# A change to a kernel

A Trainium2 kernel in raw Bass. Each change is traced through the code before it is run; then its result is given, and at the end why.

## The inputs

From the reference program:

~~~python
D_MODEL = 1024
BATCH = 1
SEQ = 256
DEPTH = 1
CHUNK = 64
N_MEM = 256
EPS = 1e-6
NEG_INF = -1e30
N_NORMS = 6
BRANCH_DIM = D_MODEL // 2
N_BRANCH = 3
HEAD_DIM = 64
A_Q_HEADS = BRANCH_DIM // HEAD_DIM
A_KV_HEADS = 2
A_GROUP = A_Q_HEADS // A_KV_HEADS
A_Q_DIM = A_Q_HEADS * HEAD_DIM
A_KV_DIM = A_KV_HEADS * HEAD_DIM
WINDOW = 128
WINDOW_CHUNKS = WINDOW // CHUNK
ATT_BLOCK = 128
SGU_CHUNK = 128
SGU_GROUPS = 4
SGU_DIM = BRANCH_DIM
SGU_GROUP_DIM = SGU_DIM // SGU_GROUPS
POOL_WINDOWS = (2, 4, 8, 16)
POOL_GROUPS = 4
POOL_DIM = BRANCH_DIM
POOL_GROUP_DIM = POOL_DIM // POOL_GROUPS
IN_SIZES = (A_Q_DIM, A_KV_DIM, A_KV_DIM, SGU_DIM, SGU_DIM, POOL_DIM, N_BRANCH * D_MODEL)
IN_DIM = A_Q_DIM + 2 * A_KV_DIM + 2 * SGU_DIM + POOL_DIM + N_BRANCH * D_MODEL
MEM_HEADS = 4
MEM_HEAD_DIM = 128
MEM_DIM = MEM_HEADS * MEM_HEAD_DIM
D_FF = 4 * D_MODEL
DEPTH_2 = 2
N_A = DEPTH_2 // 2
N_B = DEPTH_2 - N_A
N_HEADS = D_MODEL // HEAD_DIM
N_META = 16
BLOCK = 128
CONV_WIDTH = 3
def setup_inputs(seed=0):
    out = dict(first_inputs(seed))
    for name, value in second_inputs(seed + 1).items():
        if name != "x":
            out[name + "_2"] = value
    return out
def setup_inputs(seed=0):
    import zlib
    import numpy as np
    out = dict(_drawn_inputs(seed))
    spreads = {}
    factors = {'attn_sinks': 8.0,
     'norm_mix_g_2': 5.196,
     'norm_ffn_g_2': 4.959,
     'ffn_conv_b_2': 8.0,
     'rw_w1_2': 8.0,
     'rw_w2_2': 8.0,
     'rw_a0_2': 4.356,
     'rw_a1_2': 4.645,
     'rw_a2_2': 4.725,
     'rw_lnx_g_2': 64.0,
     'rw_lnx_b_2': 64.0,
     'kv_norm_g_2': 26.658,
     'final_norm_g_2': 8.082}
    for name, (base, spread) in spreads.items():
        noise = np.random.default_rng([zlib.crc32(name.encode()), seed]).standard_normal(out[name].shape)
        drawn = base * np.exp(spread * noise) if base else spread * noise
        out[name] = __import__('jax').numpy.asarray(drawn.astype(out[name].dtype))
    for name, factor in factors.items():
        out[name] = (out[name] * factor).astype(out[name].dtype)
    return out
~~~

## The kernel

This version passes the check below. Parts that the changes do not touch are left out, as marked.

~~~python
from contextlib import ExitStack
from dataclasses import dataclass
import numpy as np
import concourse.bass as bass
from concourse import mybir
ALU = mybir.AluOpType
ACT = mybir.ActivationFunctionType
F32 = mybir.dt.float32
AX_X = mybir.AxisListType.X
P = 128
D = 1024
KT = D // P
S = 256
META = 16
L = S + META
RING = 8
BLK = 8 * P
EPS = 1e-6
GN_EPS = 64e-5
NEG = -1e30
GB = 4
# ... lines 22 to 32 left out
FIRST = {}
_n = 0
for _name, _count in STREAM:
    FIRST[_name] = _n
# ... lines 37 to 46 left out
N_COLS = _n
CH = 64
LEVELS = (2, 4, 8, 16, 32)
NC = 5
def shape_constants():
# ... lines 52 to 54 left out
    parts = {
# ... lines 56 to 62 left out
        "causal0": np.concatenate([(h < t) & (t < META), (h <= t) & (t < META)], axis=1),
        "pairs": (h // 2 == t // 2) & (h > t),
        "pairs0": (h // 2 == t // 2) & (h > t) & (h < META),
        "ident64": h == t,
        "scan": np.tile(((np.arange(L) != 0) & (np.arange(L) % CH != META)).astype(np.float32), (P, 1)),
    }
    c2 = np.arange(2 * P)[None, :]
# ... lines 70 to 75 stand in the diff
    back[:16] = heads.transpose(2, 1, 0)
    parts["from_head"] = back.reshape(P, KT * P)
    parts["strict_neg"] = np.where(r < c, 0.0, NEG)
    parts["meta_rows"] = np.repeat(h < META, 8, axis=1)
    t = np.arange(16) + 1
    parts["inv_cnt"] = np.tile(np.concatenate([1.0 / np.minimum(t, w) for w in (2, 4, 8, 16)]), (P, 1))
    at, n = {}, 0
    for k, v in parts.items():
# ... lines 84 to 86 left out
CONSTS, CONST_AT = shape_constants()
class Chain:
    def __init__(self, eng, sem):
        self.eng, self.sem, self.n, self.loop = eng, sem, 0, None
    def __call__(self, ins):
        ins.then_inc(self.sem, 1)
        self.n += 1
        self.eng.wait_ge(self.sem, self.n if self.loop is None else self.loop * self.per + self.n)
# ... lines 95 to 99 left out
class Marks:
    def __init__(self, sem, names):
        self.sem, self.names, self.next = sem, names.split(), 0
    def reach(self, ins, name):
        assert self.names[self.next % len(self.names)] == name, (self.names[self.next], name)
        self.next += 1
        ins.then_inc(self.sem, 1)
    def wait(self, eng, name, it=None):
        n = self.names.index(name) + 1
        eng.wait_ge(self.sem, n if it is None else it * len(self.names) + n)
class Steps:
    def __init__(self, sem, steps):
        self.sem, self.at, n = sem, {}, 0
        for step in steps.split():
            name, count = step.split(":")
            self.at[name], n = n, n + int(count)
    def wait(self, eng, name, n=1):
        eng.wait_ge(self.sem, self.at[name] + n)
# ... lines 118 to 139 left out
        self.t, self.width, self.at = tensor, width, 0
# ... lines 141 to 152 left out
def program(nc, stream, x_t, mem_t, meta_t, cols_d, consts_d, sinks_d, ws_t, b_sp, w_pool,
            w1_d, a1_d, g1_d, w2_d, a2_d, g2_d, out_t):
    with ExitStack() as ctx:
        def sem(name):
            return ctx.enter_context(nc.semaphore(name))
        ring = ctx.enter_context(nc.sbuf_tensor("ring", [P, RING, BLK], F32))
# ... lines 159 to 161 left out
        small = ctx.enter_context(nc.sbuf_tensor("small", [P, 64], F32))
        rs = ctx.enter_context(nc.sbuf_tensor("rs", [P, L], F32))
        width = (212863 // 4) - (RING * BLK + CONSTS.shape[1] + N_COLS + KT * L + 64 + L) - 16
        width -= width % 8
        arena = ctx.enter_context(nc.sbuf_tensor("arena", [P, width], F32))
        ps = ctx.enter_context(nc.psum_tensor("ps", [P, 8, 512], F32))
        def const(name, rows=P):
            a, b = CONST_AT[name]
            return consts[0:rows, a:b]
        def col(name, k, rows=P):
            return cols[0:rows, COLS[name] + k:COLS[name] + k + 1]
        def col_wide(name, k, n, t):
            a = COLS[name] + k
            return cols[:, a:a + n].unsqueeze(2).to_broadcast([P, n, t])
        def over(a, n):
            return a.unsqueeze(1).to_broadcast([P, n, a.shape[1]])
        ident = const("ident")
# ... lines 179 to 196 left out
        lora_at = one.at
# ... lines 198 to 229 left out
        used = sem("blocks_used")
# ... lines 231 to 234 left out
        ev = {}
# ... lines 236 to 277 left out
        def product_at(y, i, p, more=1):
            bank, at = y.place[p]
# ... lines 280 to 285 left out
        def arrived(eng, b, it=None):
            v = 16 * (b // RING + 1)
            eng.wait_ge(landed[b % RING], v if it is None else it * 16 + v)
# ... lines 289 to 291 left out
        kkn, r_y = ar[:, 0], ar[:, 1]
        bb, k2 = bk[:, 0], bk[:, 1]
        vv, gg = two.take(KT, L), two.take(KT, L)
        lw_at = two.at
        lw = two.take(KT, L)
        s16a, s16b = two.take(L), two.take(L)
# ... lines 298 to 301 left out
        tw, ta, tg0, tg1 = two.take(L), two.take(L), two.take(L), two.take(L)
# ... lines 303 to 308 left out
        xm = [two.take(KT, L) for _ in range(3)]
# ... lines 310 to 314 left out
        en = two.take(KT, L)
# ... lines 316 to 377 left out
        four = Space(arena, width)
        ZW = L + (L - P) + META
# ... lines 380 to 382 left out
        assert four.at <= KT * L * 2 + 4 * L + F2 * L
        ZC = [0, L, L + L - P]
        for name in ("upq", "rw_r", "rw_k", "rw_v", "lora", "exp_kk", "exp_rk", "rw_o", "ffa_up", "ffa_down",
# ... lines 386 to 396 stand in the diff
            return t0, META if c == 0 else CH
        def levels_of(c):
            return LEVELS[:3] if c == 0 else LEVELS
# ... lines 400 to 402 left out
        u_ready, t_added = [sem(f"inv_u{i}") for i in range(2)], [sem(f"inv_added{i}") for i in range(2)]
        def past(c, more):
            return sum(len(levels_of(d)) + more for d in range(c % 2, c, 2))
# ... lines 406 to 410 left out
        o_ready, o_copied = sem("chunk_out"), sem("chunk_out_copied")
# ... lines 412 to 420 left out
        def take_wait(eng):
            eng.sem_inc(passed, 1)
        def gps(n, w=L):
            return ps[:, n, 0:w]
        def second_sync(sp):
            for i in range(4):
                sp.wait_ge(final, i + 1)
# ... lines 428 to 433 stand in the diff
                if k_mix > 1:
                    pe.wait_ge(mixed, k_mix)
                for k in range(KT):
                    if k_mix == 1 and k % 2 == 0:
                        pe.wait_ge(mix_part, k // 2 + 1)
                    last = mm(ps[0:m1 - m0, bank, 0:L], w[:, k, m0:m1], buf[:, k, :], k == 0, k == KT - 1)
                if mark:
                    pe2.reach(last, mark)
            lora_in(xm[0], w1s, 0, 64, 4, "w1", 1)
            lora_in(xm[1], a1s, 0, 64, 5, "a1", 2)
            pe.wait_ge(rooted, 9)
            lora_in(xm[2], g1s, 0, P, 6, None, 3)
            lora_in(xm[2], g1s, P, 160, 7, "g1", 3)
            pe.sem_inc(ev["rw_r"], GB)
            pe.sem_inc(ev["rw_k"], GB)
# ... lines 449 to 454 stand in the diff
                    j = j0 + n
                    pe.wait_ge(ev["lora"], j + 1)
                    o = gps(4 + j % GB)
                    last = mm(o, w[0:src.shape[0], n * P:(n + 1) * P], src, True, w_b is None)
                    if w_b is not None:
                        last = mm(o, w_b[0:32, n * P:(n + 1) * P], src_b, False, True)
                    last.then_inc(lora_mm, 1)
            act2m.wait(pe, "tg1")
            lora_out(w2s, tw[0:64, :], 0)
            pe.wait_ge(ev["rw_r"], GB + 8)
# ... lines 465 to 480 stand in the diff
            dve2.wait(pe, "kk_sq")
            to_heads(xx, 0, "kk_sum")
            lora_out(g2s, tg0[:, :], 16, g2t, tg1[0:32, :])
            pe.wait_ge(mixed, 6)
            dve2.wait(pe, "kk_inv")
# ... lines 486 to 513 stand in the diff
                mm(gps(bank), const("mean"), sqb[:, 0, :], True, False)
                pe.wait_ge(res_sq, 8 * i + 8)
                mm(gps(bank), const("mean"), sqb[:, 7, :], False, True).then_inc(summed, 1)
            def ffn(name, i, before):
                up, down = name + "_up", name + "_down"
                pe.sem_inc(ev[up], GB)
                pe.wait_ge(ev[before], GB + 6)
                tiles(up, FIRST[up], 2 * F2, hf, L, norm=lambda k: pe.wait_ge(res_scaled, 8 * i + k + 1),
# ... lines 522 to 527 left out
            pe.sem_inc(ev["sb_k"], GB)
            pe.wait_ge(ev["ffa_down"], 6)
            tiles("sb_k", FIRST["sb_k"], 2, hf, L, bank0=4, norm=lambda k: pe.wait_ge(res_scaled, 8 + k + 1),
# ... lines 531 to 534 left out
            pe.sem_inc(ev["sb_v"], GB)
            seven_products(pe, mm, "sb_v", lambda: pe.wait_ge(ev["sb_k"], GB + 8))
            pe.wait_ge(ev["sb_v"], GB + 6)
            pe.sem_inc(ev["sb_q"], GB)
# ... lines 539 to 547 left out
        def seven_products(pe, mm, name, second=None):
# ... lines 549 to 553 left out
            for i in range(y.i0, y.n):
# ... lines 555 to 558 left out
                for g, n in enumerate(y.groups):
                    b, done = y.block(i, g), 4 * y.group(i, g)
# ... lines 561 to 568 left out
                    for p in ORDER:
                        if p in (6, 7, 3):
                            pe.wait_ge(w_summed, done + {6: 2, 7: 3, 3: 4}[p])
                        bank = y.place[p][0]
# ... lines 573 to 585 left out
        def weight_sums(dve, tt, name, i, g):
            y = SEVEN[name]
            b, done = y.block(i, g), 4 * y.group(i, g)
# ... lines 589 to 600 left out
        def x_sums(link, tt, name, at=slice(None)):
# ... lines 602 to 607 left out
        def seven_vector(dve, tt, name, quads, then=None):
# ... lines 609 to 618 left out
        def chunk_tensor(pe, mm):
# ... lines 620 to 635 left out
            def slope(c):
                bank = 2 * (c % 2)
# ... lines 638 to 723 left out
            def answer(c):
# ... lines 725 to 730 left out
                for q in range(KT):
                    for p in range(2):
                        last = mm(ps[HALF[p], 5, q * CH:q * CH + w], uv[c % 2][:, q, p, :],
                                  gram[c][:, q, p, CH:CH + w], True, c == 0)
                    if c:
                        for p in range(2):
                            r = HALF[p]
# ... lines 738 to 743 stand in the diff
            grams(1)
            flip(0)
            flip(1)
# ... lines 747 to 810 left out
            solve(3)
            grow_y(4, 32)
            gain(3)
# ... lines 814 to 823 stand in the diff
            with eng.Fori(0, 2) as it:
                turn(2, it)
                turn(3, it)
            for t in range(6, 10):
                turn(t, None)
        def unit(eng, s, u, it):
            if u >= 0:
                eng.wait_ge(s, u + 1 if it is None else it * 2 + (u + 1))
# ... lines 832 to 873 left out
        def load_lora(act):
            for dst, src in ((w1s, w1_d), (a1s, a1_d), (g1s, g1_d), (w2s[0:64, :], w2_d), (a2s[0:64, :], a2_d),
                             (g2s, g2_d[0:P, :]), (g2t[0:32, :], g2_d[P:160, :])):
                act.dma_start(dst, src).then_inc(ld_l, 16)
        def second_scalar(act, link, f, root, squares_of_res):
            cp = nc.scalar.copy
            squares_of_res(xm[0], res, res_up, 0)
            root(6, L, which=9)
            pe2.wait(act, "w1")
            act2m.reach(f(tw[0:64, :], ps[0:64, 4, 0:L], ACT.Tanh), "tw")
            pe2.wait(act, "a1")
            act2m.reach(cp(ta[0:64, :], ps[0:64, 5, 0:L]), "ta")
# ... lines 886 to 891 stand in the diff
                    f(ep, cum, ACT.Exp).then_inc(decays_up, 1)
                    f(en, cum, ACT.Exp, scale=-1.0).then_inc(decays_up, 1)
                    f(epre, epre, ACT.Exp).then_inc(decays_up, 1)
                if j == 16:
                    dve2.wait(act, "kk_floor")
                    act2m.reach(f(s16a[0:16, :], s16a[0:16, :], ACT.Sqrt), "kk_root")
                act.wait_ge(lora_mm, j + 1)
                n, src = j % 8, gps(4 + j % GB)
                if j < 8:
                    ins = f(lw[:, n, :], src, ACT.Sigmoid, bias=col("w0", n))
                elif j < 16:
                    ins = f(bb[:, n, :], src, ACT.Sigmoid, bias=col("a0", n))
                else:
                    ins = cp(gg[:, n, :], src)
                ins.then_inc(ev["lora"], 1)
            for j in range(8):
# ... lines 908 to 919 stand in the diff
            root(7, L, which=11)
            for name in ("sb_k", "sb_v", "sb_q"):
                for i in range(SEVEN[name].i0, 4):
# ... lines 923 to 925 left out
            ffn_scalar(act, f, root, "ffb", 1, 12)
            residual_scalar(act, f, "ffb_down", ("fin_g", 0), seven=0)
            root(4, L, which=13)
        def residual_scalar(act, f, name, gain, seven):
            for j in range(KT):
# ... lines 931 to 933 left out
                f(sqb[:, j, :], res[:, j, :], ACT.Square).then_inc(res_sq, 1)
                f(hf[:, j, :], res[:, j, :], ACT.Copy, scale=col(gain[0], gain[1] + j)).then_inc(res_scaled, 1)
# ... lines 936 to 958 left out
        def chunk_scalar(act):
            f, cp = nc.scalar.activation, nc.scalar.copy
            def turn(c):
                if c < NC - 1:
# ... lines 963 to 965 left out
                    for p in range(2):
                        src = ps[:, 6 + p, :].rearrange("p (q j) -> p q j", q=KT)
                        if c:
                            ins = cp(low[c % 2][:, :, p, :], src)
                        else:
                            ins = f(low[0][:, :, p, :], src, ACT.Copy, scale=const("meta_rows")[:, 0:1])
                        ins.then_inc(low_copied, 1)
                act.wait_ge(turned, 2 * c + 2 if c < NC - 1 else 2 * c + 1)
                if c >= 2:
                    act.wait_ge(o_ready, c - 1)
                for p in range(2):
                    s_ = HALF[1 - p]
                    cp(uv[c % 2][s_, :, p, :], ps[s_, 5, :].rearrange("p (q j) -> p q j", q=KT)).then_inc(v_copied, 1)
            def keys(c):
# ... lines 980 to 984 left out
                cp(akv[c % 2], ps[:, 6, :].rearrange("p (q j) -> p q j", q=KT)).then_inc(akv_copied, 1)
            def upper(c):
                act.wait_ge(uu_ready, c + 1)
                cp(uv[c % 2][HALF[1], :, 1, :], ps[HALF[1], 4, :].rearrange("p (q j) -> p q j", q=KT)
                   ).then_inc(u_upper, 1)
            def answer(c):
                t0, w = span_of(c)
# ... lines 992 to 1002 stand in the diff
                unit(act, k_vt, u, it)
                unit(act, k_o, u - 2, it)
                nc.scalar.copy(vk2[:, b], ps[:, 7, 0:3 * P].rearrange("p (a b) -> p a b", a=3)).then_inc(k_vk, 1)
                unit(act, k_z, u, it)
                f(ee[b], ps[:, 2 * b:2 * b + 2, 0:ZW], ACT.Abs, scale=0.125).then_inc(k_abs, 1)
                unit(act, k_abs, u, it)
                f(ee[b], ee[b], ACT.Exp, scale=-1.0).then_inc(k_exp, 1)
                unit(act, k_exp, u, it)
                f(ee[b], ee[b], ACT.Ln, bias=one_c).then_inc(k_ln, 1)
            if 1 <= t <= 8:
                u, b = t - 1, (t - 1) % 2
                unit(act, k_arg, u, it)
# ... lines 1015 to 1020 stand in the diff
            link(tt(hn, res[:], col_wide("mix_g", 0, KT, L), ALU.mult))
            normed_to(hn, 9, L, 4)
            dve.wait_ge(normed, 2)
            for i in range(4):
                c = slice(2 * i, 2 * i + 2)
                link(tt(xx[:, c, :], hnp[:, c, 0:L], hn[:, c, :], ALU.subtract))
                for k in (2 * i, 2 * i + 1):
                    last = stt(out=xm[0][:, k, :], in0=xx[:, k, :], scalar=col("rw_mix", 8 + k), in1=hn[:, k, :],
                               op0=ALU.mult, op1=ALU.add)
                last.then_inc(mix_part, 1)
            dve.sem_inc(mixed, 1)
            for j, (which, buf) in enumerate(((4, 1), (5, 2), (0, 0), (2, 1), (3, 2)), 1):
                if j >= 3:
                    pe2.wait(dve, ("w1", "a1", "g1")[j - 3])
# ... lines 1035 to 1037 left out
                last.then_inc(mixed, 1)
            dve.wait_ge(mixed, 6)
            take("rw_r", FIRST["rw_r"], 8, r_y, L)
            dve.wait_ge(ev["lora"], GB + 8)
            link(ts(lw, lw, -float(np.exp(-0.5)), None, ALU.mult))
            for q in range(KT):
                ins = v.tensor_tensor_scan(cum[:, q, :], const("scan"), lw[:, q, :], 0.0, ALU.mult, ALU.add)
            link(ins)
            tt(epre, cum, lw, ALU.subtract).then_inc(decays_summed, 1)
# ... lines 1047 to 1050 left out
            pe2.wait(dve, "kk_sum")
            dve2.reach(ts(s16a[0:16, :], ps[0:16, 0, 0:L], 1e-24, None, ALU.max), "kk_floor")
            act2m.wait(dve, "kk_root")
            dve2.reach(v.reciprocal(s16a[0:16, :], s16a[0:16, :]), "kk_inv")
            dve.wait_ge(ev["lora"], GB + 16)
            link(stt(out=hnp[:, :, 0:L], in0=bb, scalar=-1.0, in1=col_wide("k_a", 0, KT, L), op0=ALU.add,
                     op1=ALU.mult))
# ... lines 1058 to 1073 stand in the diff
            stt(out=kkn, in0=kkn, scalar=-1.0, in1=epre, op0=ALU.mult, op1=ALU.mult)
# ... lines 1075 to 1102 stand in the diff
                    tt(res[:, j, :], res[:, j, :], gps(j % GB), ALU.add).then_inc(ev[name], 1)
            def quads_to_res(name, i, which, queries=False):
                y = SEVEN[name]
                q = QUADS[name][i % 2]
# ... lines 1107 to 1127 left out
                dve.wait_ge(used, y.block(i + 1))
# ... lines 1129 to 1139 left out
            def quads_scaled(name, i, dst):
# ... lines 1141 to 1145 left out
                dve.wait_ge(used, y.block(i + 1))
                dve.wait_ge(p1_kept, y.pair(i) + 1)
                link(tt(u2, p1, product_at(y, i, 6), ALU.add))
                tt(quarters[:, 2, :], p1, product_at(y, i, 2), ALU.add)
                link(tt(uv, two(7), over(u2, 2), ALU.add))
                tt(quarters[:, 0:4:3, :], uv, two(4), ALU.add)
# ... lines 1152 to 1158 stand in the diff
            seven_vector(dve, tt, "rw_o", lambda i: quads_to_res("rw_o", i, 0))
            inverse_root(10, L)
            ffn_vector(dve, link, tt, stt, "ffa", 0)
# ... lines 1162 to 1166 left out
            for j in range(2):
                dve.wait_ge(used, FIRST["sb_k"] + j + 1)
                tt(kT[:, j, :], gps(4 + j), rs[:, 0:L], ALU.mult).then_inc(ev["sb_k"], 1)
# ... lines 1170 to 1187 left out
            for i in range(4):
                part = hf[:, 2 * i:2 * i + 2, META:L]
                tt(part, part, over(rs[:, META:L], 2), ALU.mult).then_inc(final, 1)
        def ffn_vector(dve, link, tt, stt, name, layer):
# ... lines 1192 to 1194 left out
            def pair(m, it=None):
                add = (lambda x: x) if it is None else (lambda x: it * 8 + x)
                addp = (lambda x: x) if it is None else (lambda x: it * 4 + x)
                for s in (2 * m, 2 * m + 1):
                    dve.wait_ge(used, add(b + s + 1))
                    tt(uu[:, s % 4, :], gps(s % GB), rs[:, 0:L], ALU.mult).then_inc(ev[name + "_up"], 1)
                for s in (2 * m, 2 * m + 1):
                    dve.wait_ge(ffc, add(layer * 2 * F2 + s + 1))
                    for back, tap in ((1, 1), (2, 0)):
# ... lines 1204 to 1206 left out
                        ins = stt(out=c, in0=uu[:, s % 4, 0:L - back], scalar=w, in1=c, op0=ALU.mult,
# ... lines 1208 to 1210 left out
                        else:
                            ins.then_inc(conv_done, 1)
                dve.wait_ge(conv_done, add(layer * 2 * F2 + 2 * m + 2))
                dve.wait_ge(ffs, addp(layer * F2 + m + 1))
                dst = act2[:, m, :] if it is None else act2[:, bass.ds(it * 4 + m, 1), :]
                tt(dst, cu[:, (2 * m) % 4, :], cu[:, (2 * m + 1) % 4, :], ALU.mult).then_inc(ffm, 1)
# ... lines 1217 to 1222 left out
                link.leave(5)
            weight_sums(dve, tt, name + "_down", 0, 0)
            for m in (20, 21):
# ... lines 1226 to 1232 stand in the diff
            def grams(c):
                for hq in range(2):
                    dve.wait_ge(gram_ready, 2 * c + hq + 1)
                    for p in range(2):
                        tt(gram[c][:, 4 * hq:4 * hq + 4, p, :],
                           ps[:, 4 + 2 * hq + p, :].rearrange("p (q j) -> p q j", q=4),
                           over(const("causal" if c else "causal0"), 4), ALU.mult).then_inc(gram_masked, 1)
            def slope(c):
                dve.wait_ge(slope_ready, c + 1)
                if c >= 2:
                    dve.wait_ge(u_ready[c % 2], past(c, 1))
                tt(ysb[c % 2], blocks(2 * (c % 2)), over(const("pairs" if c else "pairs0"), KT),
                   ALU.mult).then_inc(y_masked[c % 2], 1)
                dve.wait_ge(y_masked[c % 2], past(c, 1) + 1)
                tt(tm[c % 2], ysb[c % 2], ident, ALU.add).then_inc(t_added[c % 2], 1)
            def flip(c):
                dve.wait_ge(u_ready[c % 2], past(c, 1) + 1)
                tt(tmt[c], blocks(2 * (c % 2)), ident, ALU.add).then_inc(t_added[c % 2], 1)
            def grow_y(c, m):
                li = LEVELS.index(m)
                dve.wait_ge(y_ready[c % 2], past(c, 0) + li + 1)
                dve.wait_ge(u_ready[c % 2], past(c, 1) + li + 1)
                tt(ysb[c % 2], blocks(2 * (c % 2)), over(const(f"level{m}"), KT), ALU.mult).then_inc(y_masked[c % 2], 1)
            def grow_u(c, m):
                li = LEVELS.index(m)
                dve.wait_ge(u_ready[c % 2], past(c, 1) + li + 2)
# ... lines 1259 to 1334 left out
            recall(3)
            grow_u(4, 16)
            lower(3)
# ... lines 1338 to 1345 stand in the diff
            if t <= 7:
                b = t % 2
                unit(dve, k_abs, t, it)
                unit(dve, k_w, t - 2, it)
                z = ps[:, 2 * b:2 * b + 2, 0:ZW]
                for a, w in diag:
                    stt(out=zs[b][:, :, a:a + w], in0=z[:, :, a:a + w], scalar=0.125,
# ... lines 1353 to 1355 left out
                ts(ll[b], z, 0.125, 0.0, ALU.mult, ALU.max).then_inc(k_zr, 1)
# ... lines 1357 to 1360 left out
            if t <= 7:
                unit(dve, k_ln, t, it)
                unit(dve, k_zr, t, it)
                stt(out=ll[b], in0=ll[b], scalar=-1.0, in1=ee[b], op0=ALU.mult,
                    op1=ALU.subtract).then_inc(k_l1, 1)
# ... lines 1366 to 1370 left out
            if t >= 2:
                u = t - 2
                unit(dve, k_o, u, it)
                dst = oT[:, u, :] if it is None else oT[:, bass.ds(it * 2 + u, 1), :]
# ... lines 1375 to 1433 left out
        def _(pe):
            def mm(out, lhs, rhs, start=True, stop=True):
                return nc.tensor.matmul(out, lhs, rhs, start=start, stop=stop)
            def tiles(name, b0, n, rhs, t, j0=0, norm=None, bank0=0, after=None):
                e = ev[name]
                def body(s, it=None):
                    b, j = b0 + s, j0 + s
                    arrived(pe, b, it)
                    pe.wait_ge(e, j + 1 if it is None else it * RING + (j + 1))
                    for k in range(KT):
                        if callable(norm) and s == 0:
                            norm(k)
                        elif norm and s == 0:
                            slice_done(norm_part, normed, norm, k)
                        last = mm(ps[:, bank0 + j % GB, 0:t], ring[:, b % RING, k * P:(k + 1) * P], rhs[:, k, :],
                                  k == 0, k == KT - 1)
                    last.then_inc(used, 1)
                turns = n // RING if n >= 2 * RING else 0
                head = n - turns * RING
                for s in range(head):
                    body(s)
                    if s == 0 and after:
                        after()
                if turns:
                    with pe.Fori(0, turns) as it:
                        for s in range(head, head + RING):
                            body(s, it)
# ... lines 1461 to 1493 left out
            pe.sem_inc(ev["gate"], GB)
            tiles("gate", FIRST["in"] + 18, 8, h, S)
# ... lines 1496 to 1506 left out
            tiles("gate", FIRST["in"] + 26, 16, h, S, j0=8)
# ... lines 1508 to 1553 left out
            for u in range(24):
# ... lines 1555 to 1558 left out
                src = (ya, yb, yc)[u % 3]
# ... lines 1560 to 1684 left out
        def _(act):
            link = Chain(act, act_chain)
            f = nc.scalar.activation
            def root(bank, t, scale=1.0, which=0):
                act.wait_ge(summed, which)
                f(rs[:, 0:t], ps[:, bank, 0:t], ACT.Sqrt, bias=eps_c, scale=scale).then_inc(rooted, 1)
# ... lines 1691 to 1703 left out
            for j in range(4, 18):
# ... lines 1705 to 1708 left out
                src = ps[:, j % GB, 0:S]
# ... lines 1710 to 1744 left out
            for g in range(4):
                last = f(yc[:, g, :], ps[:, 2 + g // 2, (g % 2) * S:(g % 2 + 1) * S], ACT.Copy,
                         scale=col("pool_scale", g))
# ... lines 1748 to 1752 left out
            def squares_of_y(name, n, t, g, sc, sqv=None, ybuf=None, n0=0, seven=False):
                for j in range(n):
# ... lines 1755 to 1757 left out
                    ins = f(sq2(sqv)[:, j, :], sq2(ybuf, 1)[:, j, :], ACT.Square)
# ... lines 1759 to 1773 left out
            def square(dst, src):
                f(dst, src, ACT.Square).then_inc(tail_act.sem, 1)
# ... lines 1776 to 1794 left out
            for e in range(8):
                act.wait_ge(mm_m, e // 4 + 1)
                ins = f(msc[:, e, :], ps[:, 4 + e // 2, (e % 2) * 256:(e % 2) * 256 + 256], ACT.Exp,
                        bias=small[:, 16 + e:17 + e], scale=128 ** -0.5, accum_out=small[:, 24 + e:25 + e])
# ... lines 1799 to 1815 left out
            def scaled_hf(hh):
                for k in range(KT):
                    tail_dve.wait(act, ("res_ym0", "res_ym1")[hh], k // 4 + 1)
                    f(h[:, k, HALVES[hh]], xr[:, k, HALVES[hh]], ACT.Copy,
                      scale=col("g_norm", 32 + k)).then_inc(tail_act.sem, 1)
# ... lines 1821 to 1845 left out
        def _(dve):
            link = Chain(dve, dve_chain)
            v = nc.vector
            tt, stt, ts = v.tensor_tensor, v.scalar_tensor_tensor, v.tensor_scalar
# ... lines 1850 to 1860 left out
            def normed_to(dst, which, t, n):
                inverse_root(which, t)
                for i in range(4):
                    part = dst[:, 2 * i:2 * i + 2, :]
# ... lines 1865 to 1892 left out
            for r in range(2):
# ... lines 1894 to 1898 left out
                for q in range(8 // per):
                    ins = stt(out=sc[:, per * q:per * q + per, :],
# ... lines 1901 to 1937 left out
            for u in range(24):
# ... lines 1939 to 1943 left out
                src, g = ps[:, u % GB, 0:S], gates[:, 8 * br + n, :]
# ... lines 1945 to 2143 left out
    both = lambda w: w.reshape(*w.shape[:-1], 2, F2, P).swapaxes(-3, -2).reshape(w.shape)
    up2 = both(a["ffn_up_2"])
    parts = {
        "in": blocks_of(w_in), "branch": pair(br), "out": blocks_of(a["w_out"][0]),
        "mem_kv": blocks_of(a["w_kv_mem"][0]), "mem_q": blocks_of(a["w_q_mem"][0]), "mem_o": pair(mem_o),
        "up": blocks_of(a["w_up"][0]), "down": deep_blocks(a["w_down"][0], 4),
        "rw_r": blocks_of(a["rw_wr_2"][0]), "rw_k": blocks_of(a["rw_wk_2"][0]),
        "rw_v": blocks_of(a["rw_wv_2"][0]), "rw_o": blocks_of(a["rw_wo_2"][0]),
# ... lines 2152 to 2162 left out
    g1 = a["rw_g1_2"][0]
    wide = lambda w: np.ascontiguousarray(w.reshape(KT, P, -1).transpose(1, 0, 2))
    ins = {
        "stream": stream, "x_t": feature_tiles(a["x"][0]), "mem_t": feature_tiles(a["mem"][0]),
        "meta_t": feature_tiles(a["meta_tokens_2"]), "cols": np.ascontiguousarray(cols),
        "consts": CONSTS, "sinks": np.tile(a["attn_sinks"], (P, 1)),
        "ws_t": np.ascontiguousarray(a["w_spatial"][0].transpose(2, 0, 1)),
        "b_sp": a["b_spatial"][0].reshape(1, 512),
# ... lines 2171 to 2182 left out
~~~

## The check

Each version is built for the chip and then run in the instruction-level simulator with its race detector on. The run must end, and the outputs must be finite and agree with the reference within bounds. A version can fail by a data race, a semaphore race, a deadlock, NaN or inf, wrong values, a read of memory that it has not written, or a refusal by the build. The simulator fills memory that was never written with NaN and refuses most reads of bytes that still belong to an earlier tile. The race detector takes semaphore waits and drains, with what follows from them, as order. Queue order serves between TensorE's matmuls and transposes, except in the row-tile case below; on another engine it does not order a compute instruction's write after an earlier compute instruction's read, whatever the distance. It also counts as data races, when nothing orders them, two engines on one PSUM bank and 32-partition quadrant, reads included; two matmuls from different row tiles of one tiling mode into one bank and quadrant; and two Pool instructions in which different Q7 cores both read or both write the same 16 partitions, the cores being counted from each operand's start partition. A wait on an engine's compute instruction covers its earlier compute instructions. Most reads of SBUF or PSUM bytes last written under another tensor's name are refused, padding included.

## Change 1, to the kernel above

~~~diff
--- before.py
+++ after.py
@@ -70,6 +70,7 @@
     parts["att1"] = np.where(((r < 64) & (c2 >= 192)) | ((r >= 64) & (c2 < 64)), NEG, 0.0)
     for m in LEVELS:
         parts[f"level{m}"] = (h // (2 * m) == t // (2 * m)) & (h % (2 * m) >= m) & (t % (2 * m) < m)
+    parts["centre"] = (r == c) - (r // CH == c // CH) / CH
     heads = (2 * np.arange(KT)[None, :, None] + r[:, :, None] // 64) == np.arange(16)[None, None, :]
     parts["to_head"] = heads.reshape(P, KT * 16)
     back = np.zeros((P, KT, P))
@@ -386,11 +387,23 @@
                      "sb_k", "sb_v", "sb_q", "sb_o", "ffb_up", "ffb_down"):
             ev[name] = sem("ev_" + name)
         ld_l = sem("ld_lora")
-        mixed, mix_part, gated, centred_sq = sem("mixed"), sem("mixed_slices"), sem("gated"), sem("centred_squares")
-        lora_mm, head_mm, lnx, y_root = sem("lora_mm"), sem("head_mm"), sem("lnx"), sem("y_root")
-        pe2 = Marks(sem("time_mix_pe"), "w1 a1 g1 kk_sum rk_sum y_sum yv_sum")
-        act2m = Marks(sem("time_mix_act"), "tw ta tg tg1 kk_root")
-        dve2 = Marks(sem("time_mix_dve"), "kk_sq kk_floor kk_inv rk kkn rk_kept mu var y_inv")
+        mixed, mix_part, gated = sem("mixed"), sem("mixed_slices"), sem("gated")
+        lora_mm, head_mm = sem("lora_mm"), sem("head_mm")
+        pe2 = Marks(sem("time_mix_pe"), "heads_turned w1 a1 g1 kk_sum rk_sum")
+        act2m = Marks(sem("time_mix_act"), "tw ta tg tg1 heads_kept kk_root")
+        dve2 = Marks(sem("time_mix_dve"), "heads_scaled kk_sq kk_floor kk_inv rk kkn rk_kept")
+        y_pe = Steps(sem("y_pe"), "centred_a:4 sum_a:1 spread_a:4 centred_b:1 sum_b:1 spread_b:1")
+        y_act = Steps(sem("y_act"), "squared_a:4 root_a:1 squared_b:1 root_b:1")
+        y_dve = Steps(sem("y_dve"), "gated_a:4 var_a:1 inv_a:1 gated_b:1 var_b:1 inv_b:1")
+        TA, TB = META + CH * (NC - 2), CH
+        PART_A, PART_B = slice(0, TA), slice(TA, L)
+        BANK_A, SPREAD_A = (2, 3, 0, 1), (2, 3, 7, 6)
+        rkv, y_sq = en, k2
+        head_at = lora_at + KT * (64 + 64 + 160) + 4 * D + 5 * KT * L + KT * NC
+        assert head_at + 6 * P <= width
+        def scaled_heads(n):
+            return (arena[:, head_at + n * P:head_at + (n + 1) * P] if n < 6 else rs[:, (n - 6) * P:(n - 5) * P])[0:16, :]
+        heads_by_gain = xm[2][:, 0, 0:KT * 16].rearrange("p (n h) -> p n h", n=KT)
         HALF = [slice(0, CH), slice(CH, P)]
         def span_of(c):
             t0 = 0 if c == 0 else META + CH * (c - 1)
@@ -428,6 +441,10 @@
                 sp.dma_start(out_t[:, 2 * i:2 * i + 2, :], hf[:, 2 * i:2 * i + 2, META:L]).then_inc(stored, 16)
             sp.wait_ge(stored, 16 * 4)
         def second_tensor(pe, mm, tiles, total):
+            dve2.wait(pe, "heads_scaled")
+            for n in range(KT):
+                last = nc.tensor.transpose(ps[0:16, n // 4, (n % 4) * P:(n % 4 + 1) * P], heads_by_gain[:, n, :], ident)
+            pe2.reach(last, "heads_turned")
             total(6, xm[0], KT, L, "r1", squares=(0, 5))
             pe.wait_ge(ld_l, 16 * 7)
             def lora_in(buf, w, m0, m1, bank, mark, k_mix):
@@ -449,6 +466,7 @@
             pe.sem_inc(ev["rw_v"], GB)
             pe.sem_inc(ev["lora"], GB)
             pe.wait_ge(mixed, 4)
+            act2m.wait(pe, "heads_kept")
             tiles("rw_r", FIRST["rw_r"], 8, xm[0], L)
             def lora_out(w, src, j0, w_b=None, src_b=None):
                 for n in range(KT):
@@ -465,16 +483,14 @@
             pe.wait_ge(mixed, 5)
             tiles("rw_k", FIRST["rw_k"], 8, xm[1], L)
             lora_out(a2s, ta[0:64, :], 8)
-            def to_heads(src, bank, mark, done=None):
+            def to_heads(src, bank, mark):
                 for n in range(KT):
-                    if done is not None:
-                        pe.wait_ge(done, n + 1)
                     last = mm(ps[0:16, bank, 0:L], const("to_head")[:, n * 16:(n + 1) * 16], src[:, n, :],
                               n == 0, n == KT - 1)
                 pe2.reach(last, mark)
-            def from_heads(src, name, j0=0):
-                for n in range(KT):
-                    pe.wait_ge(ev[name], j0 + n + 1)
+            def from_heads(src, name, n0=0, n1=KT):
+                for n in range(n0, n1):
+                    pe.wait_ge(ev[name], n + 1)
                     mm(gps(4 + n % GB), const("from_head")[0:16, n * P:(n + 1) * P], src[0:16, :]
                        ).then_inc(head_mm, 1)
             pe.wait_ge(ev["rw_k"], GB + 8)
@@ -486,28 +502,41 @@
             pe.wait_ge(ev["lora"], GB + 24)
             pe.sem_inc(ev["exp_kk"], GB)
             from_heads(s16a, "exp_kk")
-            tiles("rw_v", FIRST["rw_v"], 8, xm[2], L)
             pe.wait_ge(ev["exp_kk"], GB + 8)
             dve2.wait(pe, "rk")
             to_heads(hnp[:, :, 0:L], 5, "rk_sum")
+            tiles("rw_v", FIRST["rw_v"], 4, xm[2], L)
+            dve2.wait(pe, "rk_kept")
+            pe.sem_inc(ev["exp_rk"], GB)
+            from_heads(s16b, "exp_rk", 0, 4)
+            tiles("rw_v", FIRST["rw_v"] + 4, 3, xm[2], L, j0=4)
+            from_heads(s16b, "exp_rk", 4, 6)
+            tiles("rw_v", FIRST["rw_v"] + 7, 1, xm[2], L, j0=7)
+            from_heads(s16b, "exp_rk", 6, 8)
             pe.wait_ge(ev["rw_v"], GB + 8)
-            dve2.wait(pe, "rk_kept")
+            pe.wait_ge(ev["exp_rk"], GB + 8)
             chunk_tensor(pe, mm)
-            pe.wait_ge(o_copied, NC)
-            to_heads(r_y, 4, "y_sum")
-            dve2.wait(pe, "mu")
-            from_heads(s16a, "exp_kk", 8)
-            to_heads(lw, 0, "yv_sum", centred_sq)
-            dve2.wait(pe, "y_inv")
-            from_heads(s16a, "exp_kk", 16)
-            pe.wait_ge(ev["exp_kk"], GB + 24)
-            pe.sem_inc(ev["exp_rk"], GB)
-            from_heads(s16b, "exp_rk")
+            def first_outputs(j, part, freed, g0, slices):
+                b = FIRST["rw_o"] + j
+                if g0 == 0:
+                    arrived(pe, b)
+                for k in range(KT):
+                    if j == 0:
+                        pe.wait_ge(gated, g0 + k // slices + 1)
+                    last = mm(ps[:, j, part], ring[:, b % RING, k * P:(k + 1) * P], bb[:, k, part],
+                              k == 0, k == KT - 1)
+                if freed:
+                    last.then_inc(used, 1)
+            y_dve.wait(pe, "gated_b")
+            first_outputs(0, PART_A, False, 0, 2)
+            y_dve.wait(pe, "inv_b")
+            for n in range(KT):
+                last = mm(ps[:, 5, n * TB:(n + 1) * TB], scaled_heads(n), s16a[0:16, PART_B])
+            last.then_inc(y_pe.sem, 1)
+            first_outputs(1, PART_A, False, 0, 2)
+            for j in range(2):
+                first_outputs(j, PART_B, True, 4, 4)
             pe.sem_inc(ev["rw_o"], GB)
-            def gated_slice(k):
-                if k % 2 == 0:
-                    pe.wait_ge(gated, k // 2 + 1)
-            tiles("rw_o", FIRST["rw_o"], 2, bb, L, norm=gated_slice)
             seven_products(pe, mm, "rw_o")
             def total_of(i, bank):
                 pe.wait_ge(sq_added, i + 1)
@@ -738,6 +767,12 @@
                             last = mm(ps[r, 5, q * CH:q * CH + w], states[(c - 1) % 2][r, q, :],
                                       ar[r, 1, q, t0:t0 + w], False, True)
                 last.then_inc(o_ready, 1)
+            def centre_a(i):
+                if i == 0:
+                    pe.wait_ge(o_copied, NC - 1)
+                for n in (2 * i, 2 * i + 1):
+                    last = mm(ps[:, BANK_A[i], (n % 2) * TA:(n % 2 + 1) * TA], const("centre"), r_y[:, n, PART_A])
+                last.then_inc(y_pe.sem, 1)
             grams(0)
             slope(0)
             slope(1)
@@ -814,10 +849,34 @@
             answer(3)
             grow_u(4, 32)
             turn(4)
+            centre_a(0)
+            centre_a(1)
             keys(4)
+            pe.wait_ge(t_added[0], past(4, 2) + 2 + len(levels_of(4)))
+            centre_a(2)
+            centre_a(3)
             recall(4)
+            y_act.wait(pe, "squared_a", 4)
+            for n in range(KT):
+                last = mm(ps[0:16, 7, 0:TA], const("to_head")[:, n * 16:(n + 1) * 16], y_sq[:, n, PART_A],
+                          n == 0, n == KT - 1)
+            last.then_inc(y_pe.sem, 1)
             solve(4)
             answer(4)
+            y_dve.wait(pe, "inv_a")
+            for n in range(KT):
+                last = mm(ps[:, SPREAD_A[n // 2], (n % 2) * TA:(n % 2 + 1) * TA], scaled_heads(n), s16a[0:16, PART_A])
+                if n % 2:
+                    last.then_inc(y_pe.sem, 1)
+            pe.wait_ge(o_copied, NC)
+            for n in range(KT):
+                last = mm(ps[:, 0, n * TB:(n + 1) * TB], const("centre"), r_y[:, n, PART_B])
+            last.then_inc(y_pe.sem, 1)
+            y_act.wait(pe, "squared_b")
+            for n in range(KT):
+                last = mm(ps[0:16, 4, 0:TB], const("to_head")[:, n * 16:(n + 1) * 16], y_sq[:, n, PART_B],
+                          n == 0, n == KT - 1)
+            last.then_inc(y_pe.sem, 1)
         def stick_units(eng, turn):
             turn(0, None)
             turn(1, None)
@@ -886,6 +945,10 @@
             pe2.wait(act, "g1")
             act2m.reach(f(tg0, ps[:, 6, 0:L], ACT.Sigmoid), "tg")
             act2m.reach(f(tg1[0:32, :], ps[0:32, 7, 0:L], ACT.Sigmoid), "tg1")
+            pe2.wait(act, "heads_turned")
+            for n in range(KT):
+                last = cp(scaled_heads(n), ps[0:16, n // 4, (n % 4) * P:(n % 4 + 1) * P])
+            act2m.reach(last, "heads_kept")
             for j in range(24):
                 if j == 8:
                     act.wait_ge(decays_summed, 1)
@@ -908,12 +971,6 @@
                 act.wait_ge(used, FIRST["rw_v"] + j + 1)
                 cp(vv[:, j, :], gps(j % GB)).then_inc(ev["rw_v"], 1)
             chunk_scalar(act)
-            dve2.wait(act, "var")
-            f(s16a[0:16, :], s16a[0:16, :], ACT.Sqrt).then_inc(y_root, 1)
-            for n in range(KT):
-                act.wait_ge(ev["exp_kk"], GB + 16 + n + 1)
-                ins = f(kkn[:, n, :], kkn[:, n, :], ACT.Identity, scale=col("lnx_g", n), bias=col("lnx_b", n))
-                ins.then_inc(lnx, 1)
             residual_scalar(act, f, "rw_o", ("ffn_g", 0), seven=1)
             ffn_scalar(act, f, root, "ffa", 0, 10)
             residual_scalar(act, f, "ffa_down", ("kv_g", 0), seven=0)
@@ -992,11 +1049,29 @@
                 act.wait_ge(o_ready, c + 1)
                 cp(ar[:, 1, :, t0:t0 + w], ps[:, 5, :].rearrange("p (q j) -> p q j", q=KT)[:, :, 0:w]
                    ).then_inc(o_copied, 1)
+            def squared_a(i):
+                y_pe.wait(act, "centred_a", i + 1)
+                f(y_sq[:, 2 * i:2 * i + 2, PART_A], ps[:, BANK_A[i], 0:2 * TA].rearrange("p (n t) -> p n t", n=2),
+                  ACT.Square).then_inc(y_act.sem, 1)
+            def root(name, part):
+                y_dve.wait(act, "var_" + name)
+                f(s16a[0:16, part], s16a[0:16, part], ACT.Sqrt).then_inc(y_act.sem, 1)
             for c in range(NC):
                 turn(c)
+                if c == NC - 1:
+                    squared_a(0)
+                    squared_a(1)
                 keys(c)
+                if c == NC - 1:
+                    squared_a(2)
+                    squared_a(3)
                 upper(c)
+                if c == NC - 1:
+                    root("a", PART_A)
                 answer(c)
+            y_pe.wait(act, "centred_b")
+            f(y_sq[:, :, PART_B], ps[:, 0, :].rearrange("p (n t) -> p n t", n=KT), ACT.Square).then_inc(y_act.sem, 1)
+            root("b", PART_B)
         def stick_scalar(act, f, t, it):
             if t <= 7:
                 u, b = t, t % 2
@@ -1015,6 +1090,8 @@
                 f(ee[b], zs[b], ACT.Exp).then_inc(k_w, 1)
         def second_vector(dve, link, v, tt, stt, ts, inverse_root, residual, normed_to, take):
             cpv = v.tensor_copy
+            dve2.reach(tt(heads_by_gain, const("to_head").rearrange("p (n h) -> p n h", n=KT),
+                          col_wide("lnx_g", 0, KT, 16), ALU.mult), "heads_scaled")
             dve.wait_ge(sqd, 5)
             link(v.memset(hnp[:, :, 0:1], 0.0))
             hn = hnp[:, :, 1:L + 1]
@@ -1058,16 +1135,14 @@
             link(stt(out=k2, in0=hnp[:, :, 0:L], scalar=1.0, in1=k2, op0=ALU.add, op1=ALU.mult))
             link(tt(hnp[:, :, 0:L], r_y, k2, ALU.mult))
             dve2.reach(tt(hnp[:, :, 0:L], hnp[:, :, 0:L], col_wide("r_k", 0, KT, L), ALU.mult), "rk")
-            def heads_times(dst, src, name, mm0, op=ALU.mult, ext=None):
-                for n in range(KT):
-                    dve.wait_ge(head_mm, mm0 + n + 1)
-                    tt(dst[:, n, :], src[:, n, :], gps(4 + n % GB), op).then_inc(ev[name], 1)
-                    if ext is not None:
-                        ext(n)
-            heads_times(kkn, kkn, "exp_kk", 0)
+            for n in range(KT):
+                dve.wait_ge(head_mm, n + 1)
+                tt(kkn[:, n, :], kkn[:, n, :], gps(4 + n % GB), ALU.mult).then_inc(ev["exp_kk"], 1)
             dve.wait_ge(ev["exp_kk"], GB + 8)
             dve2.reach(tt(bb, kkn, bb, ALU.mult), "kkn")
             dve2.wait(dve, "kkn")
+            pe2.wait(dve, "rk_sum")
+            dve2.reach(cpv(s16b[0:16, :], ps[0:16, 5, 0:L]), "rk_kept")
             dve.wait_ge(decays_up, 3)
             tt(bb, bb, en, ALU.mult)
             tt(k2, k2, en, ALU.mult)
@@ -1075,28 +1150,44 @@
             v.tensor_copy(dec, ep[:, :, META - 1:L:CH])
             link(tt(r_y, r_y, ep, ALU.mult))
             dve.sem_inc(scan_fed, 1)
-            pe2.wait(dve, "rk_sum")
-            dve2.reach(cpv(s16b[0:16, :], ps[0:16, 5, 0:L]), "rk_kept")
-            chunk_vector(dve, link, v, tt, cpv)
-            dve.wait_ge(o_copied, NC)
-            pe2.wait(dve, "y_sum")
-            dve2.reach(ts(s16a[0:16, :], ps[0:16, 4, 0:L], 1.0 / 64, None, ALU.mult), "mu")
-            def square(n):
-                dve.wait_ge(ev["exp_kk"], GB + 8 + n + 1)
-                tt(lw[:, n, :], kkn[:, n, :], kkn[:, n, :], ALU.mult).then_inc(centred_sq, 1)
-            heads_times(kkn, r_y, "exp_kk", 8, ALU.subtract, square)
-            pe2.wait(dve, "yv_sum")
-            dve2.reach(ts(s16a[0:16, :], ps[0:16, 0, 0:L], 1.0 / 64, GN_EPS, ALU.mult, ALU.add), "var")
-            dve.wait_ge(y_root, 1)
-            dve2.reach(v.reciprocal(s16a[0:16, :], s16a[0:16, :]), "y_inv")
-            heads_times(kkn, kkn, "exp_kk", 16)
-            heads_times(r_y, vv, "exp_rk", 24)
-            dve.wait_ge(lnx, 8)
-            dve.wait_ge(ev["exp_rk"], GB + 8)
-            for i in range(4):
-                c = slice(2 * i, 2 * i + 2)
-                link(tt(kkn[:, c, :], kkn[:, c, :], r_y[:, c, :], ALU.add))
-                tt(bb[:, c, :], kkn[:, c, :], gg[:, c, :], ALU.mult).then_inc(gated, 1)
+            for n in range(KT):
+                dve.wait_ge(head_mm, KT + n + 1)
+                dve.wait_ge(ev["rw_v"], GB + n + 1)
+                tt(rkv[:, n, :], vv[:, n, :], gps(4 + n % GB), ALU.mult).then_inc(ev["exp_rk"], 1)
+                dve.wait_ge(ev["exp_rk"], GB + n + 1)
+                dve.wait_ge(ev["lora"], GB + 24)
+                stt(out=rkv[:, n, :], in0=rkv[:, n, :], scalar=col("lnx_b", n), in1=gg[:, n, :], op0=ALU.add,
+                    op1=ALU.mult)
+            def gate(name, src, part, ns):
+                tt(kkn[:, ns, part], src, gg[:, ns, part], ALU.mult).then_inc(y_dve.sem, 1)
+            def variance(name, bank, part, t):
+                y_pe.wait(dve, "sum_" + name)
+                ts(s16a[0:16, part], ps[0:16, bank, 0:t], 1.0 / 64, GN_EPS, ALU.mult, ALU.add).then_inc(y_dve.sem, 1)
+            def inverse(name, part):
+                y_act.wait(dve, "root_" + name)
+                v.reciprocal(s16a[0:16, part], s16a[0:16, part]).then_inc(y_dve.sem, 1)
+            def outputs(src, part, ns):
+                link(tt(kkn[:, ns, part], kkn[:, ns, part], src, ALU.mult))
+                tt(bb[:, ns, part], kkn[:, ns, part], rkv[:, ns, part], ALU.add).then_inc(gated, 1)
+            def gate_a(i):
+                y_act.wait(dve, "squared_a", i + 1)
+                gate("a", ps[:, BANK_A[i], 0:2 * TA].rearrange("p (n t) -> p n t", n=2), PART_A, slice(2 * i, 2 * i + 2))
+            def outputs_a(i):
+                y_pe.wait(dve, "spread_a", i + 1)
+                outputs(ps[:, SPREAD_A[i], 0:2 * TA].rearrange("p (n t) -> p n t", n=2), PART_A, slice(2 * i, 2 * i + 2))
+            chunk_vector(dve, link, v, tt, cpv, gate_a, variance, inverse)
+            outputs_a(0)
+            y_act.wait(dve, "squared_b")
+            gate("b", ps[:, 0, :].rearrange("p (n t) -> p n t", n=KT), PART_B, slice(0, KT))
+            outputs_a(1)
+            variance("b", 4, PART_B, TB)
+            outputs_a(2)
+            inverse("b", PART_B)
+            outputs_a(3)
+            y_pe.wait(dve, "spread_b")
+            for i in range(2):
+                outputs(ps[:, 5, 4 * TB * i:4 * TB * (i + 1)].rearrange("p (n t) -> p n t", n=4), PART_B,
+                        slice(4 * i, 4 * i + 4))
             def add_to_res(name, i):
                 for j in range(2):
                     dve.wait_ge(used, FIRST[name] + j + 1)
@@ -1152,7 +1243,7 @@
                 link(tt(quarters[:, 1, :], uv[:, 0, :], product_at(y, i, 5), ALU.add))
                 part = dst[:, 2 * i:2 * i + 2, :]
                 tt(part, part, over(rs[:, 0:L], 2), ALU.mult).then_inc(ev[name], 2)
-            dve.wait_ge(gated, 4)
+            dve.wait_ge(gated, 6)
             x_sums(link, tt, "rw_o")
             weight_sums(dve, tt, "rw_o", 1, 0)
             add_to_res("rw_o", 0)
@@ -1226,7 +1317,7 @@
                 pair(m)
             dve.wait_ge(ffm, layer * (2 + F2) + 2 + F2)
             x_sums(link, tt, name + "_down", slice(10, 11))
-        def chunk_vector(dve, link, v, tt, cpv):
+        def chunk_vector(dve, link, v, tt, cpv, gate_a, variance, inverse):
             def blocks(bank):
                 return ps[:, bank, :].rearrange("p (q j) -> p q j", q=KT)
             ident = over(const("ident64"), KT)
@@ -1338,8 +1429,14 @@
             grow_y(4, 32)
             gain(3)
             grow_u(4, 32)
+            gate_a(0)
+            gate_a(1)
             recall(4)
+            gate_a(2)
+            gate_a(3)
             lower(4)
+            variance("a", 7, PART_A, TA)
+            inverse("a", PART_A)
         def stick_vector(dve, t, it, v, tt, stt, ts, cpv):
             diag = [(ZC[i], min(P, L - i * P)) for i in range(3)]
             rest = [(P, L), (L + P, L + P + META)]
~~~

### Trace

1. The hunks, in order.
- Constant `centre` [128,128] is added.
- Marks and Steps are redefined. `PART_A`, `PART_B`, `BANK_A`, `SPREAD_A`, `rkv = en`, `y_sq = k2`, `scaled_heads` (arena and `rs`) and `heads_by_gain` (in `xm[2]`) appear.
- PE: eight transposes into banks 0 and 1; a `heads_kept` wait before `rw_r`.
- PE: `to_heads` and `from_heads` get new arguments; `rw_v` is split 4+3+1 between `exp_rk` spreads.
- PE: the old y section becomes `first_outputs` and `spread_b`.
- PE chunk tail: `centre_a`, `sum_a`, `spread_a`, centred B, sum B.
- ACT: copies of the heads, squares and roots; the `lnx` loop goes.
- DVE: `heads_scaled`, an earlier `rk_kept`, the `rkv` loop, gates, variance, inverse and outputs; `gated` becomes 6; chunk hooks.

2. Shapes. TA = 16+64·3 = 208 and TB = 64, so together they make L = 272. A pair of A tiles takes 416 fp32 columns, under 512. The B tiles take 8·64 = 512, exactly one bank. `centre` is (r==c) minus 1/64 inside each 64-block, and it is symmetric, so lhsT use yields y−mean. Bool minus float is a legal numpy operation.

3. Do the Steps counts match the increments?
- PE: centred_a 1–4, sum_a 5, spread_a 6–9 (incremented at odd n), centred_b 10, sum_b 11, spread_b 12, issued in that order.
- ACT: squares 1–4, root_a 5, squared_b 6, root_b 7.
- DVE: gate_a 1–4, var_a 5, inv_a 6, gate b 7, var_b 8, inv_b 9. `outputs_a(0)` before gate b touches only `gated`.
- Marks: `heads_turned` comes before w1; `heads_kept` lies between tg1 and kk_root; `rk_kept` follows kkn. All agree.

4. Can DVE's mixing overwrite `heads_by_gain` too early? The mix with j=2 writes `xm[2]`. DVE first passes `inverse_root(9)`, which follows ACT's root on `summed` 9, and PE's total(6) is issued after the transposes. The Trainium skill's TensorE page says matmuls complete in program order, so the transposes are done. Closed.

5. `scaled_heads(6)` and `scaled_heads(7)` overwrite `rs[0:16, 0:256]`. DVE's normalisation reads `rs` earlier. ACT's copies come after the g1 mark, which needs `mixed` 3, issued after `normed_to`. The next printed write of `rs` is root 10, on totals that PE produces after spread_b. That is ordered.

6. Banks 0 and 1 get [16,128] transposes, four per bank. PE waits for `heads_scaled`, so earlier DVE reads are finished. The last ACT readers of the first phase are left out. ACT's copies finish before `rw_r`, through `heads_kept`. The input is 128×16 and the identity 128×128, so the operands are legal.

7. Does the `rw_v` interleaving block? PE adds 4 to `exp_rk`. n=0..3 need 1..4 and pass. `rw_v` j=4..6 need ACT copies 0..2. Then n=4,5 need `exp_rk` 5,6, which are DVE's n=0,1. DVE needs `head_mm` 9,10 and `rw_v` copies 0,1, all already issued. j=7 needs copy 3; n=6,7 need DVE's n=2,3. The final waits of 12 follow. Bank 5 held rk_sum; `rk_kept` is awaited before the spread with n=1 writes it. No cycle.

8. `rkv` aliases `en`. The DVE reads of `en` precede `link(tt(r_y, r_y, ep...))`, whose wait covers them. The in-place stt waits `exp_rk` GB+n+1 and `lora` GB+24. Whether chunk buffers overlay `en`, and likewise `s16a`, is decided in left-out layout lines; nothing printed shows an overlap. The arena place of the six heads is asserted against the width only.

9. Chunk tail, PE. `centre_a(0/1)` write banks 2 and 3 after `o_copied` 4; these were the odd chunks' banks. Banks 0 and 1 need the last DVE read. The `t_added[0]` wait is past(4,2)+2+5 = (3+2)+(5+2)+7 = 19. Chunk 4 adds slope, flip and five levels to 12, giving 19, so the wait ends at `grow_u(4,32)`.

10. Overwrites of live scan data? squared_a writes `k2[:, :, 0:208]`, and chunk 4 starts at 208. PE's uses of chunks 0–3, `answer(3)` included, are issued before the centring. `gate_a` writes kkn in the same columns after the square. `r_y` columns 0–207 were copied by ACT under `o_copied` 4. These close.

11. PSUM pairs. ACT squares bank `BANK_A[i]`, and DVE gates it only after `squared_a` i+1. sum_a uses bank 7 after all four squares, hence after ACT's `turn(4)`; DVE's `gain(3)` lies before the value 19. PE's `recall(4)` bank is left out. `SPREAD_A` 2, 3, 7, 6 follows inv_a, so gates and variance have read. Centred B in bank 0 follows gate_a(2), through inv_a. Sum B in bank 4 follows `o_copied` 5 and DVE's `lower(4)`. spread_b in bank 5 follows ACT's `answer(4)` copy.

12. Deadlock in the tail? ACT `turn(4)`, two squares, `keys(4)`, two squares, `upper(4)`, root a, `answer(4)`. DVE `grow_u`, two gates, recall, two gates, lower, variance, inverse. PE issues each needed product first: sum_a after four squares, solve after recall, `answer(4)` before waiting inv_a, and `o_copied` 5 only afterwards. Root a needs var_a, which needs the earlier sum_a and `lower(4)`. All advance.

13. `first_outputs(0, A)` overwrites bank 0 after `gated_b`, which itself follows squared_b, so both readers are finished. Bank 1 was last gated in A. A starts at column 0, B at 208. The second start clears bits, not data, per the Trainium skill's PSUM page, and A is already complete. `gated` waits run 1..4, then 5 and 6. DVE emits four, then two. `used` rises in block order, once per block. The ring slots are awaited in the A pass.

14. Same-engine DVE reads: kkn from gate_a is read by outputs after spread_a, which PE issued after inv_a; B passes through inv_b likewise. `outputs` links before reading its product. `gated` 6 also frees banks 2–7 for the seven products, since PE has awaited it.

15. Values: (y−μ)·gg·(g/σ) + (rk·v + b)·gg equals the former formula. The spread lhsT [16,128] holds to_head times lnx_g, transposed. The variance divides by 64 and adds GN_EPS.

16. The forecast is a pass. The riskiest new access is `centre_a(2)` into bank 0 during chunk 4, closed by the `t_added[0]` wait for 19. What remains is aliasing of `en`, `s16a` and the heads' region in unprinted layout, and `recall(4)` against bank 7; a race there would be the alternative.

Verdict before the run: it passes the check (chance of passing: 77 in 100).

### Result

The version passed the check.

## Why change 1 passed

A near version failed with a data race:

~~~text
PsumBankConflict: PSUM bank conflict (core 0): Activation READ(ps) and the earlier DVE READ(ps) both use PSUM bank 2, partitions 0-31, and nothing orders them: the earlier instruction is DVE instruction #664 and engine Activation is only synchronized with DVE instructions through #660.
Prior Instruction I-9841 : DVE TensorTensor wait:S[y_pe]>=1 out=[dt.float32@arena_set:[[38376, 128], [272, 2], [1, 208]]] in=[dt.float32@ps_set+1024:[[4096, 128], [1, 416]], dt.float32@arena_set+10880:[[38376, 128], [272, 2], [1, 208]]] op=AluOpType.mult  update:S[y_dve]++1
[cut]
~~~

From that version to this one:

~~~diff
--- before.py
+++ after.py
@@ -528,4 +528,5 @@
                 if freed:
                     last.then_inc(used, 1)
+            y_dve.wait(pe, "gated_b")
             first_outputs(0, PART_A, False, 0, 2)
             y_dve.wait(pe, "inv_b")
@@ -1170,5 +1171,5 @@
                 tt(bb[:, ns, part], kkn[:, ns, part], rkv[:, ns, part], ALU.add).then_inc(gated, 1)
             def gate_a(i):
-                y_pe.wait(dve, "centred_a", i + 1)
+                y_act.wait(dve, "squared_a", i + 1)
                 gate("a", ps[:, BANK_A[i], 0:2 * TA].rearrange("p (n t) -> p n t", n=2), PART_A, slice(2 * i, 2 * i + 2))
             def outputs_a(i):
@@ -1177,5 +1178,4 @@
             chunk_vector(dve, link, v, tt, cpv, gate_a, variance, inverse)
             outputs_a(0)
-            y_pe.wait(dve, "centred_b")
             y_act.wait(dve, "squared_b")
             gate("b", ps[:, 0, :].rearrange("p (n t) -> p n t", n=KT), PART_B, slice(0, KT))
~~~

The easiest place to break is the pair of readers on each centred bank. ACT squares `ps[:, BANK_A[i], 0:2 * TA]` and DVE multiplies the same bank by `gg`. Both only read, but the check counts two engines on one bank and quadrant as a race, reads included, and the Trainium skill's PSUM page says the same of the chip.

`y_act.wait(dve, "squared_a", i + 1)` in `gate_a` keeps the gate behind the square. The square waits for `centred_a`, so the product is covered too.

The near version waited there on `y_pe`, "centred_a". Its message shows this: a DVE TensorTensor with `wait:S[y_pe]>=1` reads `ps_set+1024`, which is bank 2 (1024/512), 416 columns. That is `gate_a(0)`. Activation was synchronised with DVE only through #660, not #664. The Activation read is likely `squared_a(0)`; the message does not name it.

The other added line, `y_dve.wait(pe, "gated_b")`, protects bank 0. Without it `first_outputs(0, PART_A)` waits first only for `gated` 1, which `outputs_a(0)` gives before gate b reads bank 0. That race was not run. The dropped `centred_b` wait costs nothing, since "squared_b" follows it.

The trace in hindsight. The forecast was right. Step 11 decided it, with "DVE gates it only after `squared_a` i+1", and step 13 closed the write to bank 0.

Step 3 is false in "touches only `gated`": `outputs` also calls `link`, which raises and waits on the DVE chain semaphore. The `y_dve` counts, 1 to 9, are unaffected. Step 1 is inexact too: `to_heads` gets no new argument, it only loses `done`.

Step 16 named `centre_a(2)` as the riskiest access; its wait for 19 recounts correctly, but the near run failed at the gates.

Steps 6, 8 and 11 rested on left-out lines: the first phase's last readers of banks 0 and 1, the layout of `en`, `s16a` and the heads, and `recall(4)`'s bank. The pass settles these for the checker.

To carry over. When a change lets two engines read one PSUM bank and quadrant straight after a matmul, check that one reader waits for the other as well as for the matmul, and that the next matmul into that bank and quadrant waits for the later reader.
